# A change to a kernel

A Trainium2 kernel in raw Bass. Each change is traced through the code before it is run; then its result is given, and at the end why.

## The inputs

From the reference program:

~~~python
D_MODEL = 1024
BATCH = 1
SEQ = 512
DEPTH = 1
GRID_W = 64
ATT_HEADS = 8
ATT_KV_HEADS = 2
ATT_HEAD_DIM = 64
ATT_WIDTH = ATT_HEADS * ATT_HEAD_DIM
ATT_KV_WIDTH = ATT_KV_HEADS * ATT_HEAD_DIM
ROPE_AXIS_DIM = ATT_HEAD_DIM // 2
ROPE_THETA = 10000.0
Q_BLOCK = 128
HG_HEADS = 4
HG_F_DIM = 128
HG_I_DIM = 128
HG_F_WIDTH = HG_HEADS * HG_F_DIM
HG_WIDTH = HG_HEADS * HG_I_DIM
HG_CHUNK = 64
MIN_FORGET = 1e-6
N_BRANCHES = 2
N_EXPERTS = 16
EC_CAPACITY_FACTOR = 2
EXPERT_FF = 2048
NORM_EPS = 1e-6
IN_SPLITS = (ATT_WIDTH, ATT_KV_WIDTH, ATT_KV_WIDTH,
             HG_F_WIDTH, HG_F_WIDTH, HG_F_WIDTH,
             HG_WIDTH, HG_WIDTH,
             N_BRANCHES * D_MODEL)
IN_WIDTH = sum(IN_SPLITS)
D_MIX = D_MODEL
C_CONV = D_MIX // 2
C_POOL = D_MIX - C_CONV
CONV_HEADS = 8
CONV_WIDTH = 31
POOL_WINDOWS = (2, 4, 8, 16)
N_POOL_GROUPS = len(POOL_WINDOWS)
POOL_GROUP = C_POOL // N_POOL_GROUPS
D_IN = 2 * C_CONV + C_POOL
RMS_EPS = 1e-6
LN_EPS = 1e-5
def setup_inputs(seed=0):
    out = dict(first_inputs(seed))
    for name, value in second_inputs(seed + 1).items():
        if name != "x":
            out[name + "_2"] = value
    return out
def setup_inputs(seed=0):
    import zlib
    import numpy as np
    out = dict(_drawn_inputs(seed))
    spreads = {}
    factors = {'ada_b': 4.084,
     'norm_mix_w': 8.0,
     'norm_ffn_w': 7.7,
     'q_norm_w': 8.0,
     'k_norm_w': 8.0,
     'hg_norm_w': 8.0,
     'b_in_2': 57.424,
     'b_dw_2': 115.526,
     'ln_b_2': 200.0,
     'g_mix_2': 8.0,
     'ln_g_2': 64.0,
     's_pool_2': 8.0,
     'g_ffn_2': 8.0}
    for name, (base, spread) in spreads.items():
        noise = np.random.default_rng([zlib.crc32(name.encode()), seed]).standard_normal(out[name].shape)
        drawn = base * np.exp(spread * noise) if base else spread * noise
        out[name] = __import__('jax').numpy.asarray(drawn.astype(out[name].dtype))
    for name, factor in factors.items():
        out[name] = (out[name] * factor).astype(out[name].dtype)
    return out
~~~

## The kernel

This version passes the check below. Parts that the changes do not touch are left out, as marked.

~~~python
from contextlib import ExitStack
import numpy as np
import concourse.bass as bass
from concourse import mybir
F32 = mybir.dt.float32
F32R = mybir.dt.float32r
ALU = mybir.AluOpType
ACT = mybir.ActivationFunctionType
AX = mybir.AxisListType.X
S, D, TC = 512, 1024, 4
BASE = 16512
KD = D // 128
NE, CAP, FF = 16, 64, 2048
EPS = 1e-6
LEVELS = (1, 2, 4, 8, 16, 32, 64)
WIN = (2, 4, 8, 16)
FT = 22
CST = {}
_o = 0
for _n, _w in (("ident", 128), ("ones", 128), ("tri", 128), ("bo64", 128), ("rot", 128), ("o128", 128),
               ("o512", 128), ("iota", 64), ("popc", 64), ("ropec", 512), ("ropes", 512), ("eps6", 1), ("eps5", 1),
               ("lev", 128 * 7)):
    CST[_n] = (_o, _w)
    _o += _w
NCST = _o
VEC = {}
# ... lines 27 to 32 left out
NVEC = _o
HEAD = -(-(NCST + NVEC + 900) // 8) * 8 + 2048
W, NR0 = 2048, 6
AR = 52992
class Arena:
    def __init__(self, nc):
        self.parts = []
        for name, start, end in (("stay", 0, HEAD), ("ring", HEAD, HEAD + NR0 * W), ("work", HEAD + NR0 * W, AR)):
            self.parts.append((start, end, nc.alloc_sbuf_tensor_at(name, [128, end - start], F32, offset=BASE + 4 * start)))
    def __getitem__(self, where):
        rows, cols = where
        for start, end, tensor in self.parts:
            if start <= cols.start < end:
                assert cols.stop <= end
                return tensor[rows, cols.start - start:cols.stop - start]
class Queue:
    def __init__(self, name):
        self.name, self.items, self.count, self.seen = name, [], 0, {}
    def wait(self, marks):
        for m in marks:
            if m is not None and self.seen.get(m[0], 0) < m[1]:
                self.seen[m[0]] = m[1]
                self.items.append(("wait", m))
    def do(self, fn, *marks):
        self.wait(marks)
        self.count += 1
        self.items.append(("inc", fn, (self.name, 1)))
        return (self.name, self.count)
    def quiet(self, fn, *marks):
        self.wait(marks)
        self.items.append(("run", fn))
    def dma(self, fn, sem, value, *marks):
        self.wait(marks)
        self.items.append(("inc", fn, (sem, 16)))
        return (sem, value)
    def emit(self, eng, sems):
        for it in self.items:
            if it[0] == "wait":
                eng.wait_ge(sems[it[1][0]], it[1][1])
            elif it[0] == "run":
                it[1](eng)
            else:
                it[1](eng).then_inc(sems[it[2][0]], it[2][1])
def build(nc, t, out):
    with ExitStack() as ctx:
        A = Arena(nc)
        PS = ctx.enter_context(nc.psum_tensor("ps", [128, 8, 512], F32))
        pe, dve, act, pool, sp = (Queue(n) for n in ("pe", "dve", "act", "pool", "sp"))
        dsems = {}
        def load(q, dst, src, sem, *marks):
            dsems[sem] = dsems.get(sem, 0) + 16
            return q.dma(lambda e: e.dma_start(dst, src), sem, dsems[sem], *marks)
        top = [0]
        def take(n):
            o = top[0]
            top[0] += n
            assert top[0] <= AR, top[0]
            return o
        def at(o, n):
            return A[:, o:o + n]
        def part(name, o, n, dtype=F32R):
            return nc.alloc_sbuf_tensor_at(name, [128, n], dtype, offset=BASE + 4 * o)
        def raw(o, dims):
            b = A[:, o:o + 1]
            return bass.AP(b.tensor, b.offset, [b.ap[0]] + [list(d) for d in dims])
        def bank(b, n=512, o=0):
            return PS[:, b, o:o + n]
        o_cst, o_vec = take(NCST), take(NVEC)
        def cst(n):
            return at(o_cst + CST[n][0], CST[n][1])
        def vec(n):
            return at(o_vec + VEC[n][0], VEC[n][1])
        def vcol(n, i):
            return at(o_vec + VEC[n][0] + i, 1)
        ident, ones, tri = cst("ident"), cst("ones"), cst("tri")
        sm = take(900)
        sm_top = [sm]
        def small(n):
            o = sm_top[0]
            sm_top[0] += n
            assert sm_top[0] <= sm + 900
            return o
# ... lines 115 to 128 left out
        def chunk(src, shape):
# ... lines 130 to 142 left out
            c.parts = [(c.ap if len(parts) == 1 else c.ap[:, n * i:n * i + n, :], v) for i, v in enumerate(parts)]
            chunks.append(c)
            return c
        def add_slot(o, marks):
            s = len(ring_o)
            ring_o.append(o)
            slots.append(s)
            last_user[s], uses[s], slot_free[s] = None, 0, tuple(marks)
        def col_chunk(w, n):
            return chunk(w[:, n * 256:(n + 1) * 256].rearrange("(k p) n -> p k n", p=128), (8, 256))
        m_vec = load(act, at(o_vec, NVEC), t["vec"], "l_vec")
        def reuse(lst):
            out = []
            for x in lst:
                out += list(x) if isinstance(x, list) else [x]
            return out
        bfree = {b: [] for b in range(8)}
        def split(src, hi, lo, *marks, free=(), by=dve):
            a = act.do(lambda e: e.activation(hi, src, ACT.Copy), *marks, *free)
            return by.do(lambda e: e.tensor_tensor(lo, src, hi.bitcast(F32), ALU.subtract), a, *marks, *free)
        class Work:
            def __init__(self, start):
                self.o = start
            def take(self, n):
                o = self.o
                self.o += n
                assert self.o <= AR, self.o
                return o
        wk = Work(work)
        hT = wk.take(4096)
        QQ, KK = wk.take(2048), wk.take(2048)
        TTa, TTb = wk.take(2048), wk.take(1024)
        q0 = wk.take(1024)
        PT = wk.take(4096)
        Vp = wk.take(1024)
        qT = wk.take(2048)
        kd = wk.take(1024)
        va = wk.take(512)
# ... lines 181 to 186 left out
        x_o, xs_o = QQ, PT
        assert PT + 4096 <= qT and QQ + 4096 <= PT
        acc_o, adab_o = tmp, PTa
        xv = t["x"].rearrange("b (c p) d -> p (b c) d", p=128)
# ... lines 191 to 202 left out
        b = dve.do(lambda e: e.tensor_tensor(at(lbv, 8), at(lbs, 8), at(lbs, 8), ALU.subtract), b)
        m_lb = dve.do(lambda e: e.tensor_scalar(at(oml, 8), at(lbv, 8), -1.0, 1.0, ALU.mult, ALU.add), b)
        def rms(x, xs, marks, free, scr, scr_marks, part=range(TC)):
            st = small(8)
            outm = []
            for c in part:
                a = act.do(lambda e, c=c: e.activation(at(scr + 1024 * (c % 2), 1024), at(x + 1024 * c, 1024), ACT.Square,
                                                       scale=1.0 / 32, accum_out=at(st + c, 1)),
                           marks[c], *(scr_marks if c == part[0] else ()))
                _, b = rsqrt(at(st + 4 + c, 1), at(st + c, 1), "eps6", a)
                outm.append(dve.do(lambda e, c=c: e.tensor_scalar(at(xs + 1024 * c, 1024), at(x + 1024 * c, 1024),
                                                                  at(st + 4 + c, 1), None, ALU.mult),
                                   b, *(free if c == part[0] else ())))
            return outm
        def rsqrt(dst, src, eps, *marks):
            a = act.do(lambda e: e.activation(dst, src, ACT.Sqrt, bias=cst(eps)), *marks, m_cst)
            return a, dve.do(lambda e: e.reciprocal(dst, dst), a)
        def rsqrt_tile(dst, src, eps, *marks):
            a = act.do(lambda e: e.activation(dst, src, ACT.Ln, bias=cst(eps)), *marks, m_cst)
            return a, act.do(lambda e: e.activation(dst, dst, ACT.Exp, scale=-0.5), a)
        def turn(xs, marks, dst, scale, shift, sc_marks, free, banks, then=None):
            outm = []
            for k in range(KD):
# ... lines 226 to 233 left out
                if k % 2 == 0:
                    m = dve.do(lambda e, k=k, bk=bk: e.tensor_scalar(
                        dst(k), bank(bk), scale(k), shift(k) if shift else None, ALU.mult,
                        *((ALU.add,) if shift else ())), p, *sc_marks, *fr)
                elif shift:
                    m = act.do(lambda e, k=k, bk=bk: e.activation(dst(k), bank(bk), ACT.Identity,
# ... lines 240 to 243 left out
                bfree[bk] = [m]
                outm.append(m)
                if then:
                    then(k, m)
            return outm
        ada_free = [None]
        ada_m = [None]
        def ada_steps(j, acc_o, *marks, add=False):
            for k in range(KD):
                c = chunk(t["ada_w"][k * 128:(k + 1) * 128, j * 2048:(j + 1) * 2048], (1, 2048))
                if k == 0 and not add:
                    m = dve.do(lambda e, c=c: e.tensor_scalar(at(acc_o, 2048), c.ap, at(cact, 1), None, ALU.mult),
                               c.mark, m_c, ada_free[0], *marks)
                else:
                    m = dve.do(lambda e, c=c, k=k: e.scalar_tensor_tensor(
                        out=at(acc_o, 2048), in0=c.ap, scalar=at(cact + k, 1), in1=at(acc_o, 2048),
                        op0=ALU.mult, op1=ALU.add), c.mark, *((m_c, *marks) if k == 0 else (m,)))
                c.released = ada_m[0] = m
                yield
        def ada_cols(acc_o, half, m, m_bias, bk, o):
            for i in range(8):
# ... lines 265 to 275 left out
        def ada_row(acc_o, half, m, m_bias, dst):
            for i in range(2):
                n = half * 1024 + 512 * i
                bk = 2 + i
                pe.quiet(lambda e, n=n, bk=bk: e.matmul(bank(bk), ones, at(acc_o + n, 512), start=True, stop=False),
                         m, m_cst, *bfree[bk])
                p = pe.do(lambda e, n=n, bk=bk: e.matmul(bank(bk), A[0:1, o_cst + CST["ones"][0]:o_cst + CST["ones"][0] + 128],
                                                         A[0:1, adab_o + n:adab_o + n + 512], start=False, stop=True), m_bias)
                r = act.do(lambda e, i=i, bk=bk: e.activation(at(dst + 512 * i, 512), bank(bk), ACT.Copy), p)
                bfree[bk] = [r]
            return p, r
        def scale_shift(bk, o_sh, o_sc, p, wname):
            sh, sc = small(8), small(8)
            m1 = dve.do(lambda e: e.tensor_copy(at(sh, 8), bank(bk, 8, o_sh)), p)
            m2 = dve.do(lambda e: e.scalar_tensor_tensor(out=at(sc, 8), in0=bank(bk, 8, o_sc), scalar=1.0, in1=vec(wname),
                                                         op0=ALU.add, op1=ALU.mult), p, m_vec)
            bfree[bk] = [m2]
            return sh, sc, m2
        for _ in ada_steps(0, acc_o, m_ab, m_zero, add=True):
            pass
        m_xs = rms(x_o, xs_o, [m_x] * 4, (), oatt, ())
# ... lines 297 to 300 left out
        ada_free[0] = p
        m_hT = turn(xs_o, m_xs, lambda k: at(hT + 512 * k, 512), lambda k: at(sc1 + k, 1), lambda k: at(sh1 + k, 1), [m_ss1], (), [0, 1, 2, 3])
        hTk = lambda k: at(hT + 512 * k, 512)
        p_turn = (pe.name, pe.count)
        dbank = [0]
        def next_bank(banks):
            dbank[0] += 1
            return banks[dbank[0] % len(banks)]
        def dense_T(bk, c, j, rhs, marks, nk=8, off=0, release=True):
            for k in range(nk):
                f = lambda e, k=k: e.matmul(bank(bk), c.ap[:, off + k, 128 * j:128 * j + 128], rhs(k),
                                            start=(k == 0), stop=(k == nk - 1))
                mk = [c.mark, marks[k]] + (bfree[bk] if k == 0 else [])
                if k < nk - 1:
                    pe.quiet(f, *mk)
                else:
                    p = pe.do(f, *mk)
            if release:
                c.released = p
            return p
        def dense_tok(bk, c, tc, n, lhs, marks, o=0):
            for k in range(8):
                f = lambda e, k=k: e.matmul(bank(bk, n, o), lhs(k, tc), c.ap[:, k, 0:n], start=(k == 0), stop=(k == 7))
                mk = [c.mark, marks[k]] + (bfree[bk] if k == 0 else [])
                if k < 7:
                    pe.quiet(f, *mk)
                else:
                    p = pe.do(f, *mk)
            c.released = p
            return p
        hT_lhs = lambda k, tc: at(hT + 512 * k + 128 * tc, 128)
        w_in = t["w_in"]
        DB = [0, 1]
        tmp_free = {i: None for i in range(4)}
        ti = [0]
        def tmp_get():
            i = ti[0] % 4
            ti[0] += 1
            return i, tmp + 512 * i
        hg_free = {"QQ": [p_turn], "KK": [p_turn], "TTa": [p_turn], "TTb": [p_turn], "q0": [p_turn], "PT": [p_turn],
                   "V": [p_turn], "sgh": [p_turn]}
        st = {}
        def hg_proj(pr):
            q_m, f_m, k_m = [None] * 2, {}, {}
            c = col_chunk(w_in, 3 + pr)
            for j in range(2):
                bk = next_bank(DB)
                p = dense_T(bk, c, j, hTk, m_hT)
                i, o = tmp_get()
                a = act.do(lambda e, bk=bk, o=o: e.activation(at(o, 512), bank(bk), ACT.Sigmoid), p, tmp_free[i])
                q_m[j] = dve.do(lambda e, bk=bk, o=o, j=j: e.tensor_tensor(at(q0 + 512 * j, 512), at(o, 512), bank(bk), ALU.mult),
                                a, *hg_free["q0"])
                bfree[bk] = [q_m[j]]
                tmp_free[i] = q_m[j]
                yield
            for dr in range(2):
                c = col_chunk(w_in, 5 + 2 * dr + pr)
                for j in range(2):
                    bk = next_bank(DB)
                    p = dense_T(bk, c, j, hTk, m_hT)
                    v = 4 * dr + 2 * pr + j
                    to = TTa + 1024 * (1 - dr) + 512 * j
                    ko = KK + 1024 * dr + 512 * j
                    qo = QQ + 1024 * (1 - dr) + 512 * j
                    a1 = act.do(lambda e, bk=bk, to=to: e.activation(at(to, 512), bank(bk), ACT.Sigmoid), p, *hg_free["TTa"])
                    a2 = act.do(lambda e, bk=bk, ko=ko: e.activation(at(ko, 512), bank(bk), ACT.Sigmoid, scale=-1.0),
                                *hg_free["KK"])
                    bfree[bk] = [a2]
                    b = dve.do(lambda e, to=to, v=v: e.tensor_scalar(at(to, 512), at(to, 512), at(oml + v, 1), at(lbv + v, 1),
                                                                     ALU.mult, ALU.add), a1, m_lb)
                    b = dve.do(lambda e, to=to: e.tensor_scalar(at(to, 512), at(to, 512), 1e-6, None, ALU.max), b)
                    f_m[dr, j] = b
                    k_m[dr, j] = dve.do(lambda e, ko=ko, v=v: e.tensor_scalar(at(ko, 512), at(ko, 512), at(oml + v, 1), None, ALU.mult), a2)
                    st["q1"] = dve.do(lambda e, qo=qo, to=to, j=j: e.tensor_tensor(at(qo, 512), at(q0 + 512 * j, 512), at(to, 512), ALU.mult),
                                      b, q_m[j], *hg_free["QQ"])
                    yield
            c = col_chunk(w_in, 9 + pr)
            for h in range(2):
                bk = next_bank(DB)
                for tc in (2 * h, 2 * h + 1):
                    p = dense_tok(bk, c, tc, 256, hT_lhs, m_hT, 256 * (tc % 2))
                m = act.do(lambda e, bk=bk, h=h: e.activation(at(Vp + 512 * h, 512), bank(bk), ACT.Copy), p, *hg_free["V"])
                bfree[bk] = [m]
                st["v"] = m
                yield
        def hg_gate(pr, banks):
            c = col_chunk(w_in, 11 + pr)
            for j in range(2):
                bk = next_bank(banks)
                p = dense_T(bk, c, j, hTk, m_hT)
                i, o = tmp_get()
                a = act.do(lambda e, bk=bk, o=o: e.activation(at(o, 512), bank(bk), ACT.Sigmoid), p, tmp_free[i])
                m = dve.do(lambda e, bk=bk, o=o, j=j: e.tensor_tensor(at(sgh + 512 * j, 512), at(o, 512), bank(bk), ALU.mult),
                           a, *hg_free["sgh"])
                bfree[bk] = [m]
                tmp_free[i] = m
                st["sgh"] = m
                yield
        gates = {}
        def branch_gates(n):
            s = slots[pos[0] % len(slots)]
            i = slots.index(s)
            slots[:], pos[0] = slots[i + 1:] + slots[:i], 0
            kept[:] = [s]
            rooms = [ring_o[s] + 512 * i for i in range(4)] + [tmp + 512 * i for i in range(4)]
            fr = [last_user[s].released] * 4 + [None] * 4
            for half in range(n):
                for br in range(2):
                    c = col_chunk(w_in, 13 + 4 * br + half)
                    for j in range(2):
                        x = 4 * half + 2 * br + j
                        for k in range(KD):
                            f = lambda e, c=c, j=j, k=k: e.matmul(bank(2), c.ap[:, k, 128 * j:128 * j + 128], hTk(k),
                                                                  start=(k == 0), stop=(k == KD - 1))
                            if k < KD - 1:
                                pe.quiet(f, c.mark, m_hT[k], *bfree[2])
                            else:
                                c.released = p = pe.do(f, m_hT[k])
                            if k in (1, 3, 5):
                                yield
                        a = act.do(lambda e, o=rooms[x]: e.activation(at(o, 512), bank(2), ACT.Sigmoid), p,
                                   fr[x] if x < 4 else tmp_free[x - 4])
                        bfree[2] = [a]
                        gates[2 * half + j, br] = (rooms[x], a)
                        yield
        kept = []
        def level_mask(li):
            return raw(o_cst + CST["lev"][0] + 128 * li, [(0, 4), (1, 128)]).bitcast(mybir.dt.uint32)
        def hg_levels(pr, HB):
            state = st["q1"]
            diag = lambda hh: raw(PT + 2048 * hh, [(640, 4), (1, 128)])
            pt_m = [None] * 2
            for hh in range(2):
                bk = next_bank(HB)
                for c in range(TC):
                    o = 512 * hh + 128 * c
# ... lines 437 to 446 left out
            tn = 1024
            yield
            for li, h in enumerate(LEVELS + (128, 256)):
                if h <= 64:
# ... lines 451 to 454 left out
                    for hh in range(2):
                        bk = next_bank(HB)
                        bks.append((hh, bk))
                        for c in range(TC):
                            o = 512 * hh + 128 * c
# ... lines 460 to 467 left out
                elif h == 128:
                    for hh in range(2):
                        bk = next_bank(HB)
                        for c in range(TC):
                            ic = c ^ 1
# ... lines 473 to 485 left out
                else:
                    for hh in range(2):
                        for dr in range(2):
                            bk = next_bank(HB)
                            for n in range(2):
                                c = 2 * dr + n
# ... lines 492 to 522 left out
                if h <= 64:
                    for hh, bk in bks:
# ... lines 525 to 527 left out
                        bfree[bk] = [pt_m[hh]]
                yield
        def raw_ps(bk, o, dims):
            b = PS[:, bk, o:o + 1]
            return bass.AP(b.tensor, b.offset, [b.ap[0]] + [list(d) for d in dims])
        ohg_m = [None] * 4
        hgt = wk.take(1024)
        KC = wk.take(1024)
        def hg_out(pr, HB):
            for hh in range(2):
                bk, bk2 = next_bank(HB), next_bank(HB)
                for jc in range(TC):
                    f = lambda e, bk=bk, jc=jc, hh=hh: e.matmul(bank(bk), at(Vp + 256 * jc + 128 * hh, 128),
                                                                at(PT + 2048 * hh + 512 * jc, 512), start=(jc == 0), stop=(jc == 3))
                    if jc < 3:
                        pe.quiet(f, st["v"], *st["pt", hh], *bfree[bk])
                    else:
                        p = pe.do(f)
                hg_free["PT"], hg_free["V"] = [p], [p]
                yield
                o = ohg + 512 * (2 * pr + hh)
                a = act.do(lambda e, bk=bk: e.activation(at(hgt, 512), bank(bk), ACT.Square), p, st.get("hgt"), st.get("hgt2"))
                p2 = pe.do(lambda e, bk2=bk2: e.matmul(bank(bk2), cst("o128"), at(hgt, 512), start=True, stop=True), a, *bfree[bk2])
                a2, b = rsqrt_tile(at(hgt + 512, 512), bank(bk2), "eps6", p2, st.get("hgt"))
                bfree[bk2] = [a2]
                b = dve.do(lambda e, bk=bk, o=o: e.scalar_tensor_tensor(out=at(o, 512), in0=bank(bk), scalar=vcol("hgw", 0),
                                                                        in1=at(hgt + 512, 512), op0=ALU.mult, op1=ALU.mult), b, p)
                bfree[bk] = [b]
                st["hgt"] = b
                st["hgt2"] = p2
                ohg_m[2 * pr + hh] = dve.do(lambda e, o=o, hh=hh: e.tensor_tensor(at(o, 512), at(o, 512), at(sgh + 512 * hh, 512), ALU.mult),
                                            b, st["sgh"])
                hg_free["sgh"] = [ohg_m[2 * pr + hh]]
                yield
        q_marks, kd_marks = [None] * 4, [None] * 2
        def head_norm(bk, p, wcol, put):
            i, o = tmp_get()
            i2, o2 = tmp_get()
            a = act.do(lambda e: e.activation(at(o, 512), bank(bk), ACT.Square), p, tmp_free[i])
            yield
            b2 = next_bank(AB)
            p2 = pe.do(lambda e: e.matmul(bank(b2), cst("bo64"), at(o, 512), start=True, stop=True), a, *bfree[b2])
            a2, b = rsqrt_tile(at(o, 512), bank(b2), "eps6", p2)
            bfree[b2] = [a2]
            b = dve.do(lambda e: e.scalar_tensor_tensor(out=at(o2, 512), in0=bank(bk), scalar=wcol, in1=at(o, 512),
                                                        op0=ALU.mult, op1=ALU.mult), b, tmp_free[i2], p)
            bfree[bk] = [b]
            yield
            b3 = next_bank(AB)
            p3 = pe.do(lambda e: e.matmul(bank(b3), cst("rot"), at(o2, 512), start=True, stop=True), b, *bfree[b3])
            r = dve.do(lambda e: e.tensor_tensor(at(o, 512), bank(b3), cst("ropes"), ALU.mult), p3)
            bfree[b3] = [r]
            g = pool.do(lambda e: e.tensor_tensor(at(o2, 512), at(o2, 512), cst("ropec"), ALU.mult), b, p3, m_cst)
            m = put(o, o2, r, g)
            tmp_free[i] = tmp_free[i2] = m
        AB = [4, 5]
        def at_proj():
            for n in range(2):
                c = col_chunk(w_in, n)
                for j in range(2):
                    bk = next_bank(DB)
                    p = dense_T(bk, c, j, hTk, m_hT)
                    yield
                    q = 2 * n + j
                    def put(o, o2, r, g, q=q):
                        q_marks[q] = dve.do(lambda e: e.tensor_tensor(at(qT + 512 * q, 512), at(o, 512), at(o2, 512), ALU.add), r, g, p_turn)
                        return q_marks[q]
                    yield from head_norm(bk, p, vcol("qn", 0), put)
                    yield
            c = col_chunk(w_in, 2)
            bk = next_bank(DB)
            p = dense_T(bk, c, 0, hTk, m_hT)
            def put(o, o2, r, g):
                b = dve.do(lambda e: e.tensor_tensor(at(o2, 512), at(o, 512), at(o2, 512), ALU.add), r, g, p_turn)
                for kv in range(2):
                    for half in range(2):
                        m = act.do(lambda e, kv=kv, half=half: e.activation(
                            A[64 * half:64 * half + 64, kd + 512 * kv:kd + 512 * kv + 512],
                            A[64 * kv:64 * kv + 64, o2:o2 + 512], ACT.Copy), b)
                    kd_marks[kv] = m
                return m
            yield from head_norm(bk, p, vcol("kn", 0), put)
            yield
            bk = next_bank(DB)
            for tc in range(TC):
                for k in range(8):
                    f = lambda e, k=k, tc=tc, bk=bk, c=c: e.matmul(bank(bk, 128, 128 * tc), hT_lhs(k, tc), c.ap[:, k, 128:256],
                                                                   start=(k == 0), stop=(k == 7))
                    if k < 7:
                        pe.quiet(f, m_hT[k], *bfree[bk])
                    else:
                        p = pe.do(f, m_hT[k])
            c.released = p
            st["va"] = act.do(lambda e, bk=bk: e.activation(at(va, 512), bank(bk), ACT.Copy), p, p_turn)
            bfree[bk] = [st["va"]]
            yield
        oatt_m = [None] * 4
        ast = small(4 * 8)
        def attention():
            pfree = [None] * 3
            SB = [3, 4, 5]
            ptfree = None
            steps = [(h, ic) for h in range(8) for ic in range(TC)]
            ready = {}
            pt_done = []
            def scores(n):
                h, ic = steps[n]
                g, po = h // 4, 64 * (h % 2)
                bk, P, so = SB[n % 3], Pb + 512 * (n % 3), ast + 4 * (n % 8)
                qo = qT + 512 * (h // 2) + 128 * ic
                p = pe.do(lambda e: e.matmul(bank(bk), A[po:po + 64, qo:qo + 128], A[po:po + 64, kd + 512 * g:kd + 512 * g + 512],
                                             start=True, stop=True), q_marks[h // 2], kd_marks[g], *bfree[bk])
                b = dve.do(lambda e: e.tensor_reduce(at(so, 1), bank(bk), AX, ALU.max), p)
                b = dve.do(lambda e: e.tensor_scalar(at(so + 1, 1), at(so, 1), -0.125, None, ALU.mult), b)
                a = act.do(lambda e: e.activation(at(P, 512), bank(bk), ACT.Exp, bias=at(so + 1, 1), scale=0.125,
                                                  accum_out=at(so + 2, 1)), b, pfree[n % 3])
                bfree[bk] = [a]
                b = dve.do(lambda e: e.reciprocal(at(so + 3, 1), at(so + 2, 1)), a)
                ready[n] = dve.do(lambda e: e.tensor_scalar(at(P, 512), at(P, 512), at(so + 3, 1), None, ALU.mult), b)
            scores(0)
            yield
            scores(1)
            yield
            for n, (h, ic) in enumerate(steps):
                g, po = h // 4, 64 * (h % 2)
                if n + 2 < len(steps):
                    scores(n + 2)
                    yield
                P = Pb + 512 * (n % 3)
                for jc in range(TC):
                    f = lambda e, P=P, jc=jc: e.transpose(bank(6, 128, 128 * jc), at(P + 128 * jc, 128), ident)
                    if jc < 3:
                        pe.quiet(f, ready[n], *bfree[6])
                    else:
                        p = pe.do(f)
                pfree[n % 3] = p
                m = act.do(lambda e, ic=ic: e.activation(raw(PTa + 128 * ic, [(512, 4), (1, 128)]),
                                                         bank(6).rearrange("p (j i) -> p j i", j=4), ACT.Copy), p, ptfree)
                bfree[6] = [m]
                pt_done.append(m)
                if ic < TC - 1:
                    continue
                yield
                for jc in range(TC):
                    f = lambda e, jc=jc, g=g, po=po: e.matmul(PS[po:po + 64, 7, :], at(va + 128 * jc + 64 * g, 64),
                                                              at(PTa + 512 * jc, 512), start=(jc == 0), stop=(jc == 3))
                    if jc < 3:
                        pe.quiet(f, st["va"], *pt_done, *(bfree[7] if h % 2 == 0 else ()))
                    else:
                        p = pe.do(f)
                ptfree = p
                pt_done = []
                if h % 2:
                    oatt_m[h // 2] = act.do(lambda e, h=h: e.activation(at(oatt + 512 * (h // 2), 512), bank(7), ACT.Copy), p, *m_xs)
                    bfree[7] = [oatt_m[h // 2]]
        def weave(*gens, until=None):
            gens = [g if isinstance(g, tuple) else (g, 1) for g in gens]
            while gens:
                for g in list(gens):
                    for _ in range(g[1]):
                        try:
                            next(g[0])
                        except StopIteration:
                            gens.remove(g)
                            if g[0] is until:
                                return
                            break
        def seq(*gens):
            for g in gens:
                yield from g
        weave(hg_proj(0))
        weave(seq(hg_levels(0, [2, 3, 6, 7]), hg_out(0, [2, 3, 6, 7])), seq(hg_gate(0, DB), at_proj()))
        att, hg = attention(), hg_proj(1)
        weave(hg, (att, 2), until=hg)
        lv, fill = seq(hg_levels(1, DB), hg_out(1, DB)), seq(hg_gate(1, [2]), branch_gates(2))
        weave(fill, lv, fill, att, fill, att, fill)
        mg = QQ
        MBK = [0, 1, 2, 3, 4, 5, 6, 7]
        mg_m = [None] * 8
        mt = [PT + 512 * i for i in range(8)]
        phase_m = [ohg_m[0], ohg_m[1], ohg_m[2], ohg_m[3]] + oatt_m
        hg_end = hg_free["QQ"] + hg_free["PT"] + hg_free["TTa"] + hg_free["q0"]
        acc2 = TTa
        m_ab = load(act, A[0:1, adab_o:adab_o + 2048], t["ada_b"][:, 2048:4096], "l_ab", *oatt_m, (pe.name, pe.count))
        sh2, sc2 = small(8), small(8)
        def modulation(m_ab):
            yield from ada_steps(1, acc2, *hg_end)
            _, m_gate1 = ada_row(acc2, 0, ada_m[0], m_ab, gate1_o)
            p = ada_cols(acc2, 1, ada_m[0], m_ab, 7, 0)
            ada_free[0] = p
            m_shift = dve.do(lambda e: e.tensor_copy(at(sh2, 8), bank(7, 8)), p)
            bfree[7] = [m_shift]
            m_ab = load(act, A[0:1, adab_o:adab_o + 2048], t["ada_b"][:, 4096:6144], "l_ab", p)
            yield from ada_steps(2, acc2)
            p = ada_cols(acc2, 0, ada_m[0], m_ab, 7, 0)
            m_scale = dve.do(lambda e: e.scalar_tensor_tensor(out=at(sc2, 8), in0=bank(7, 8), scalar=1.0, in1=vec("nfw"),
                                                              op0=ALU.add, op1=ALU.mult), p, m_vec)
            bfree[7] = [m_scale]
            p, m_gate2 = ada_row(acc2, 1, ada_m[0], m_ab, gate2_o)
            return m_gate1, m_shift, m_scale, p, m_gate2
        mod, mod_end = modulation(m_ab), None
        def mod_step():
            try:
                next(mod)
            except StopIteration as end:
                return end.value
        for half in range(4):
            if half >= 2:
                c0 = col_chunk(w_in, 13 + half)
                c1 = col_chunk(w_in, 17 + half)
            cols = slice(256 * half, 256 * half + 256)
            cb = chunk([t[n][:, cols].rearrange("(k p) n -> p k n", p=128) for n in ("w_branch_att", "w_branch_hg")], (8, 256))
            for j in range(2):
                d = 2 * half + j
                bb = [4 * (d % 2) + i for i in range(4)]
                fr = hg_end if d < 2 else ()
                if half < 2:
                    (s0, a0), (s1, a1) = gates[d, 0], gates[d, 1]
                else:
                    s0, s1 = mt[4 * (d % 2)], mt[4 * (d % 2) + 1]
                    p0 = dense_T(bb[0], c0, j, hTk, m_hT)
                    a0 = act.do(lambda e, s0=s0, b=bb[0]: e.activation(at(s0, 512), bank(b), ACT.Sigmoid), p0, *hg_end, mg_m[d - 2])
                    bfree[bb[0]] = [a0]
                    p1 = dense_T(bb[1], c1, j, hTk, m_hT)
                    a1 = act.do(lambda e, s1=s1, b=bb[1]: e.activation(at(s1, 512), bank(b), ACT.Sigmoid), p1, mg_m[d - 2])
                    bfree[bb[1]] = [a1]
                p2 = dense_T(bb[2], cb, j, lambda k: at(oatt + 512 * k, 512), oatt_m, nk=4)
                b2 = dve.do(lambda e, s0=s0, b=bb[2]: e.tensor_tensor(at(s0, 512), at(s0, 512), bank(b), ALU.mult), p2, a0)
                bfree[bb[2]] = [b2]
                p3 = dense_T(bb[3], cb, j, lambda k: at(ohg + 512 * k, 512), ohg_m, nk=4, off=4)
                b3 = dve.do(lambda e, s1=s1, b=bb[3]: e.tensor_tensor(at(s1, 512), at(s1, 512), bank(b), ALU.mult), p3, a1)
                bfree[bb[3]] = [b3]
                mg_m[d] = dve.do(lambda e, s0=s0, s1=s1, d=d: e.tensor_tensor(at(mg + 512 * d, 512), at(s0, 512), at(s1, 512), ALU.add),
                                 b2, b3, *fr)
                for _ in range(1 if half < 2 else 3):
# ... lines 763 to 768 left out
        X = hT
        X = AR - 4096
        m_x2 = None
        res_t = PT
        def residual_out(w, lhs, marks, X, xm, gate, gate_m, tmps, t_free, banks, then):
            cs = [col_chunk(w, n) for n in range(4)]
            for h in range(2):
                for n, c in enumerate(cs):
                    bk = next_bank(banks)
                    for tc in (2 * h, 2 * h + 1):
                        p = dense_tok(bk, c, tc, 256, lhs, marks, 256 * (tc % 2))
                    xa = raw(X + 2048 * h + 256 * n, [(1024, 2), (1, 256)])
                    pv = bank(bk).rearrange("p (a n) -> p a n", a=2)
                    if gate is None:
                        m = dve.do(lambda e, xa=xa, pv=pv: e.tensor_tensor(xa, xa, pv, ALU.add), p, *xm)
                        bfree[bk] = [m]
                    else:
# ... lines 786 to 789 left out
                        bfree[bk] = [b]
                        m = dve.do(lambda e, xa=xa, ta=ta: e.tensor_tensor(xa, xa, ta, ALU.add), b, *xm)
                        t_free[i] = m
                then(h, m)
        X = qT
# ... lines 795 to 802 left out
        def first_norm(h, m):
            m_X.extend([m, m])
            m_xs2.extend(rms(X, xs2, [m] * 4, [p_branch], oatt, [p_branch], (2 * h, 2 * h + 1)))
# ... lines 806 to 809 left out
        def logits(k):
            p = None
            for tc in range(TC):
                f = lambda e, tc=tc: e.matmul(bank(4 + tc, 16), at(h2T + 512 * k + 128 * tc, 128),
                                              at(o_vec + VEC["wr"][0] + 16 * k, 16), start=(k == 0), stop=(k == KD - 1))
                if (k, tc) != (KD - 1, TC - 1):
                    pe.quiet(f, m_h2[k], *(bfree[4 + tc] if k == 0 else ()))
                else:
                    p = pe.do(f, m_h2[k])
            return p
        def behind(k, m):
            m_h2.append(m)
            if k >= 2:
                logits(k - 2)
# ... lines 824 to 834 left out
        a = act.do(lambda e: e.activation(at(lg, 64), at(lg, 64), ACT.Exp), b)
        b = dve.do(lambda e: e.tensor_reduce(at(rst + 4, 4), r3(lg), AX, ALU.add), a)
        b = dve.do(lambda e: e.reciprocal(at(rst + 8, 4), at(rst + 4, 4)), b)
        m_aff = dve.do(lambda e: e.tensor_tensor(r3(aff), r3(lg), r16(rst + 8), ALU.mult), b)
# ... lines 839 to 873 left out
        b = dve.do(lambda e: e.scalar_tensor_tensor(out=at(posf, 64), in0=bank(4, 64), scalar=1.0, in1=at(mskT, 64),
                                                    op0=ALU.add, op1=ALU.mult), p, m_msk)
        bfree[4] = [b]
        m_pos = dve.do(lambda e: e.tensor_scalar(at(posf, 64), at(posf, 64), -1.0, None, ALU.add), b)
        route_end = [m_pos, p]
        w1 = Work(xs2 + 4096)
# ... lines 880 to 888 left out
        YE = w2.take(1024)
        OH = [w2.take(256), w2.take(256)]
        OHW = w2.take(512)
        OHWT = w2.take(512)
# ... lines 893 to 903 left out
        def gather(ex):
# ... lines 905 to 922 left out
            for k in range(KD):
                if k >= 4:
                    m = dve.do(lambda e, k=k: e.tensor_scalar(at(xeT[z] + 64 * k, 64), bank(4, 64, 64 * (k - 4)), at(sc2 + k, 1),
                                                              at(sh2 + k, 1), ALU.mult, ALU.add), p, xe_free[z], *route_end)
                    bfree[4] = [m]
                else:
                    m = act.do(lambda e, k=k: e.activation(at(xeT[z] + 64 * k, 64), bank(5, 64, 64 * k), ACT.Identity,
                                                           bias=at(sh2 + k, 1), scale=at(sc2 + k, 1)), p5, xe_free[z], *route_end)
                    bfree[5] = [m]
                xe_m[ex].append(m)
            for c in range(TC):
                one_hot[ex] = dve.do(lambda e, c=c: e.tensor_scalar(
# ... lines 935 to 946 left out
        def combine(ym):
            for tc in range(TC):
                for dh in range(2):
                    bk = 6 + dh
                    p = pe.do(lambda e, tc=tc, dh=dh, bk=bk: e.matmul(
                        bank(bk), at(OHWT + 128 * tc, 128), at(YE + 512 * dh, 512), start=True, stop=True),
                        one_hot["T"], *ym, *bfree[bk])
                    xa = at(X + 1024 * tc + 512 * dh, 512)
                    m = dve.do(lambda e, xa=xa, bk=bk: e.tensor_tensor(xa, xa, bank(bk), ALU.add), p, *m_xs2)
                    bfree[bk] = [m]
                    m_X[tc] = m
            return p
        gather(0)
        ym = pending = None
        for ex in range(NE):
# ... lines 962 to 978 left out
            xe_free[z] = p
            hg = []
            for fb in range(4):
                a = act.do(lambda e, fb=fb: e.activation(A[64:128, sg + 512 * fb:sg + 512 * fb + 512], PS[0:64, fb, :], ACT.Silu),
# ... lines 983 to 986 left out
                bfree[fb] = [m]
                hg.append(m)
            sg_free = [m]
            if ex + 1 < NE:
                gather(ex + 1)
            for fb in range(4):
                bk = 6 + fb % 2
                for q in range(4):
# ... lines 995 to 997 left out
                    if q < 3:
                        pe.quiet(f, hg[fb], *bfree[bk])
                    else:
                        pt = pe.do(f)
# ... lines 1002 to 1019 left out
            for dh in range(2):
                ym.append(dve.do(lambda e, dh=dh, z=z: e.tensor_tensor(
                    A[64 * z:64 * z + 64, YE + 512 * dh:YE + 512 * dh + 512], PS[64 * dh:64 * dh + 64, 4, :],
                    A[64 * dh:64 * dh + 64, gate2_o + 512 * dh:gate2_o + 512 * dh + 512], ALU.mult),
# ... lines 1024 to 1036 left out
        U = w1.take(4 * 542)
# ... lines 1038 to 1049 left out
        m_xs = rms(X, xs3, m_X, end, tp, end)
        m_xn = turn(xs3, m_xs, lambda k: at(xnT + 512 * k, 512), lambda k: vcol("gmix", k), None, [m_vec], end, [0, 1, 2, 3])
        p_t = (pe.name, pe.count)
        xn = lambda k: at(xnT + 512 * k, 512)
# ... lines 1054 to 1058 left out
        def tget():
            i = tn_[0] % 4
            tn_[0] += 1
            return i, tp + 512 * i
        pool_t = [w2.take(544), w2.take(544)]
        DG = w1.take(31 * 128)
# ... lines 1065 to 1070 left out
        def glu(i, cg, ca):
            bg, ba = next_bank([0, 1, 2, 3]), next_bank([0, 1, 2, 3])
            p = dense_T(bg, cg, i % 2, xn, m_xn)
            n, o = tget()
            a = act.do(lambda e: e.activation(at(o, 512), bank(bg), ACT.Sigmoid, bias=vcol("bin", 4 + i)), p, tfree[n])
            bfree[bg] = [a]
            p = dense_T(ba, ca, i % 2, xn, m_xn)
            u_m[i] = dve.do(lambda e: e.scalar_tensor_tensor(
                out=at(U + 542 * i + 30, 512), in0=bank(ba), scalar=vcol("bin", i), in1=at(o, 512),
                op0=ALU.add, op1=ALU.mult), p, a, p_t)
            bfree[ba] = [u_m[i]]
            tfree[n] = u_m[i]
        def conv(*runs):
            for n in range(max(last - first for _, first, last in runs)):
                for i, first, last in runs:
# ... lines 1086 to 1089 left out
                    if k == 0:
                        cv_m[i] = dve.do(lambda e, i=i, u=u, v=v: e.tensor_scalar(v, u, tap(i, 0), vcol("bdw", i), ALU.mult, ALU.add),
                                         u_m[i], pads, p_t)
                    else:
                        cv_m[i] = dve.do(lambda e, i=i, k=k, u=u, v=v: e.scalar_tensor_tensor(
                            out=v, in0=u, scalar=tap(i, k), in1=v, op0=ALU.mult, op1=ALU.add), cv_m[i])
        def pool_in(g, c):
            pool_dense(g, c)
            pool_window(g)
        def pool_dense(g, c):
            bk = next_bank([0, 1, 2, 3])
            po_m[g] = bk, dense_T(bk, c, g % 2, xn, m_xn)
        def pool_window(g):
            bk, p = po_m[g]
            po, w = psb + 528 * g + 16, WIN[g]
            m = act.do(lambda e: e.activation(at(po, 512), bank(bk), ACT.Identity, bias=vcol("bin", 8 + g)), p, *end)
            bfree[bk] = [m]
            cur, h, n = po, 1, 0
            while h < w:
                left, d = w - 2 * h, pool_t[n % 2] + 16
                m = dve.do(lambda e, d=d, left=left, cur=cur, h=h: e.tensor_tensor(
                    at(d - left, 512 + left), at(cur - left, 512 + left), at(cur - left - h, 512 + left), ALU.add), m, padp, *end)
                cur, h, n = d, 2 * h, n + 1
            m = dve.do(lambda e: e.tensor_tensor(at(cur, 16), at(cur, 16), at(o_cst + CST["popc"][0] + 16 * g, 16), ALU.mult), m)
            po_m[g] = dve.do(lambda e: e.scalar_tensor_tensor(
                out=at(po, 512), in0=at(cur, 512), scalar=1.0 / w, in1=at(po, 512), op0=ALU.mult, op1=ALU.subtract), m)
        def pool_out(g):
            bk = next_bank([0, 1, 2, 3])
            p = pe.do(lambda e: e.matmul(bank(bk), at(o_vec + VEC["wpool"][0] + 128 * g, 128), at(psb + 528 * g + 16, 512),
                                         start=True, stop=True), po_m[g], *bfree[bk])
            y_m[4 + g] = act.do(lambda e: e.activation(at(yT_pool + 512 * g, 512), bank(bk), ACT.Copy, scale=vcol("spool", g)), p, *end)
            bfree[bk] = [y_m[4 + g]]
        cg, ca = col_chunk(w2c, 3), col_chunk(w2c, 1)
        glu(3, cg, ca)
        glu(2, cg, ca)
        conv((2, 0, 17))
        cg, ca = col_chunk(w2c, 2), col_chunk(w2c, 0)
        glu(0, cg, ca)
        conv((2, 17, 31), (0, 0, 14))
        glu(1, cg, ca)
        for k in range(31):
            p = pe.do(lambda e, k=k: e.matmul(bank(6), at(DG + 128 * k, 128), at(U + 542 * 3 + k, 512),
                                              start=(k == 0), stop=(k == 30)), u_m[3], pads, dg[k], *bfree[6])
        cv_m[3] = act.do(lambda e: e.activation(at(cv + 1536, 512), bank(6), ACT.Identity, bias=vcol("bdw", 3)), p, p_t)
        bfree[6] = [cv_m[3]]
        conv((0, 14, 31), (1, 0, 17))
        conv((1, 17, 31))
        c = col_chunk(w2c, 5)
        pool_in(3, c)
        pool_in(2, c)
# ... lines 1140 to 1143 left out
        for i in range(4):
            d_m.append(dve.do(lambda e, i=i: e.tensor_tensor(at(cv + 512 * i, 512), at(cv + 512 * i, 512), bank(4), ALU.subtract), p))
            s_m.append(act.do(lambda e, i=i: e.activation(at(tp + 512 * i, 512), at(cv + 512 * i, 512), ACT.Square), d_m[i], *tfree))
        bfree[4] = [d_m[-1]]
        c = col_chunk(w2c, 4)
        pool_in(1, c)
        pool_out(3)
# ... lines 1151 to 1158 left out
        for i in range(4):
            b = dve.do(lambda e, i=i: e.tensor_tensor(at(cv + 512 * i, 512), at(cv + 512 * i, 512), at(rs, 512), ALU.mult), m, s_m[i])
            y_m[i] = act.do(lambda e, i=i: e.activation(at(yT_conv + 512 * i, 512), at(cv + 512 * i, 512), ACT.Silu,
                                                        bias=vcol("lnb", i), scale=vcol("lng", i)), b, p_t)
        pool_window(0)
        pool_out(1)
# ... lines 1165 to 1168 left out
        XH = part("xh", tq + 2048, 4096)
# ... lines 1170 to 1172 left out
        WH = [part(f"wh{i}", wo + 4096 * i, 2048) for i in range(2)]
        WL = [part(f"wl{i}", wo + 4096 * i + 2048, 2048) for i in range(2)]
        XL = part("xl", w2.take(4096), 4096)
# ... lines 1176 to 1179 left out
        def second_norm(h, m):
            m_X2.extend([m, m])
            m_xs.extend(rms(X, xs4, [m] * 4, y_end, scr, y_end, (2 * h, 2 * h + 1)))
# ... lines 1183 to 1188 left out
        def split_chunk(c, by=dve):
            i = wn[0] % 2
            wn[0] += 1
            m = c.released = split(c.flat, WH[i][:, :], WL[i][:, :], c.mark, free=w_free[i], by=by)
            return i, m
# ... lines 1194 to 1206 left out
        def down_chunk(n):
            return chunk(t["w_down_2"][n * 256:(n + 1) * 256, :].rearrange("(k p) n -> p k n", p=128), (2, 1024))
# ... lines 1209 to 1211 left out
        def split_x(k, m):
            nonlocal gate_w
            if k == 0:
                gate_w = split_chunk(col_chunk(t["w_gate_2"], 0), pool)
            m_x3.append(split(hidf[:, 4096 + 512 * k:4608 + 512 * k], XH[:, 512 * k:512 * k + 512], XL[:, 512 * k:512 * k + 512], m, free=end2))
        gate_w = None
        m_xn = turn(xs4, m_xs, lambda k: hidf[:, 4096 + 512 * k:4608 + 512 * k], lambda k: vcol("gffn", k), None, [m_vec], end2,
                    [0, 1, 2, 3], split_x)
        p_t = (pe.name, pe.count)
        up_w = split_chunk(col_chunk(t["w_up_2"], 0))
        for n in range(FT // 2):
            sg_m = [None] * 2
            for j in range(2):
                f_ = 2 * n + j
                o = tq + 512 * (f_ % 4)
                bk = next_bank([0, 1, 2, 3])
                p = dense_3(bk, *gate_w, j)
                sg_m[j] = act.do(lambda e, bk=bk, o=o: e.activation(at(o, 512), bank(bk), ACT.Silu), p, tqf[f_ % 4], *end2)
# ... lines 1230 to 1243 left out
        def hid_parts(n):
            o = 2048 * (n % 2)
            return XH[:, o:o + 1024], XH[:, o + 1024:o + 2048]
        mh_next = split(hidf[:, 0:1024], *hid_parts(0), hm[1], free=[p])
        for n in range(FT // 2):
            i, m = down_w[n % 2]
            z = n % 2
            HH, HL = hid_parts(n)
# ... lines 1252 to 1294 left out
        sems = {n: ctx.enter_context(nc.semaphore(n)) for n in
# ... lines 1296 to 1298 left out
        def _(e):
            sp.emit(e, sems)
        @block.scalar
        def _(e):
            act.emit(e, sems)
        @block.vector
        def _(e):
            dve.emit(e, sems)
        @block.gpsimd
        def _(e):
            pool.emit(e, sems)
        @block.tensor
        def _(e):
            pe.emit(e, sems)
def constants():
    p = np.arange(128)
    c = np.zeros((128, NCST), np.float32)
    def put(n, v):
        c[:, CST[n][0]:CST[n][0] + CST[n][1]] = v
    put("ident", np.eye(128))
# ... lines 1319 to 1346 left out
_BIG = ["ada_w", "w_in", "w_branch_att", "w_branch_hg", "w_out", "w_exp_gate", "w_exp_up", "w_exp_down",
        "w_in_2", "w_out_2", "w_gate_2", "w_up_2", "w_down_2"]
def kernel(**inputs):
# ... lines 1350 to 1355 left out
    def cols(a, k):
        return np.ascontiguousarray(a).reshape(k, 128).T
# ... lines 1358 to 1371 left out
    for n, a in arrays.items():
        feed[f"in_{n}"] = a
        t[n] = nc.dram_tensor(f"in_{n}", a.shape, mybir.dt.from_np(a.dtype), kind="ExternalInput").ap()
    out = nc.dram_tensor("out_0", (1, S, D), F32, kind="ExternalOutput").ap()
# ... lines 1376 to 1379 left out
~~~

## The check

Each version is built for the chip and then run in the instruction-level simulator with its race detector on. The run must end, and the outputs must be finite and agree with the reference within bounds. A version can fail by a data race, a semaphore race, a deadlock, NaN or inf, wrong values, a read of memory that it has not written, or a refusal by the build. The simulator fills memory that was never written with NaN and refuses most reads of bytes that still belong to an earlier tile.

## Change 1, to the kernel above

~~~diff
--- before.py
+++ after.py
@@ -582,22 +582,13 @@
             tmp_free[i] = tmp_free[i2] = m
         AB = [4, 5]
         def at_proj():
-            for n in range(2):
-                c = col_chunk(w_in, n)
-                for j in range(2):
-                    bk = next_bank(DB)
-                    p = dense_T(bk, c, j, hTk, m_hT)
-                    yield
-                    q = 2 * n + j
-                    def put(o, o2, r, g, q=q):
-                        q_marks[q] = dve.do(lambda e: e.tensor_tensor(at(qT + 512 * q, 512), at(o, 512), at(o2, 512), ALU.add), r, g, p_turn)
-                        return q_marks[q]
-                    yield from head_norm(bk, p, vcol("qn", 0), put)
-                    yield
-            c = col_chunk(w_in, 2)
-            bk = next_bank(DB)
-            p = dense_T(bk, c, 0, hTk, m_hT)
-            def put(o, o2, r, g):
+            norms = []
+            def q_put(q):
+                def put(o, o2, r, g):
+                    q_marks[q] = dve.do(lambda e: e.tensor_tensor(at(qT + 512 * q, 512), at(o, 512), at(o2, 512), ALU.add), r, g, p_turn)
+                    return q_marks[q]
+                return put
+            def k_put(o, o2, r, g):
                 b = dve.do(lambda e: e.tensor_tensor(at(o2, 512), at(o, 512), at(o2, 512), ALU.add), r, g, p_turn)
                 for kv in range(2):
                     for half in range(2):
@@ -606,9 +597,17 @@
                             A[64 * kv:64 * kv + 64, o2:o2 + 512], ACT.Copy), b)
                     kd_marks[kv] = m
                 return m
-            yield from head_norm(bk, p, vcol("kn", 0), put)
-            yield
-            bk = next_bank(DB)
+            for n in range(5):
+                if n % 2 == 0:
+                    c = col_chunk(w_in, n // 2)
+                bk = (0, 1, 7)[n % 3]
+                p = dense_T(bk, c, n % 2, hTk, m_hT)
+                for g in norms:
+                    next(g, None)
+                norms.append(head_norm(bk, p, vcol("qn" if n < 4 else "kn", 0), q_put(n) if n < 4 else k_put))
+                next(norms[-1])
+                yield
+            bk = 1
             for tc in range(TC):
                 for k in range(8):
                     f = lambda e, k=k, tc=tc, bk=bk, c=c: e.matmul(bank(bk, 128, 128 * tc), hT_lhs(k, tc), c.ap[:, k, 128:256],
@@ -618,8 +617,13 @@
                     else:
                         p = pe.do(f, m_hT[k])
             c.released = p
+            for g in norms:
+                next(g, None)
             st["va"] = act.do(lambda e, bk=bk: e.activation(at(va, 512), bank(bk), ACT.Copy), p, p_turn)
             bfree[bk] = [st["va"]]
+            yield
+            for g in norms:
+                next(g, None)
             yield
         oatt_m = [None] * 4
         ast = small(4 * 8)
@@ -696,7 +700,7 @@
             for g in gens:
                 yield from g
         weave(hg_proj(0))
-        weave(seq(hg_levels(0, [2, 3, 6, 7]), hg_out(0, [2, 3, 6, 7])), seq(hg_gate(0, DB), at_proj()))
+        weave(seq(hg_levels(0, [2, 3, 6]), hg_out(0, [2, 3, 6])), seq(hg_gate(0, DB), at_proj()))
         att, hg = attention(), hg_proj(1)
         weave(hg, (att, 2), until=hg)
         lv, fill = seq(hg_levels(1, DB), hg_out(1, DB)), seq(hg_gate(1, [2]), branch_gates(2))
~~~

### Trace

1. The hunks in order.
   - `at_proj`: the nested loop over `n`, `j` and the first `put` go. `norms`, `q_put(q)` and `k_put` come in. They touch `q_marks`, `qT` and the `tmp` slots.
   - The five projections (four q, one k) run in one loop over `bk = (0, 1, 7)[n % 3]`. `head_norm` generators are advanced by hand, so several are open together. The V projection takes `bk = 1` instead of `next_bank(DB)`.
   - After the V matmuls, `next(g, None)` runs on all norms before `st["va"]`. One more `yield` and one more round follow.
   - The first pair's `weave`: `hg_levels(0, ...)` and `hg_out(0, ...)` lose bank 7.

2. Stages of `head_norm`. Stage 1 takes two `tmp` slots and puts Square of `bank(bk)` on ACT. Stage 2 issues `p2`, the rsqrt pair and the DVE `scalar_tensor_tensor` that reads `bank(bk)` again, then sets `bfree[bk] = [b]`. Stage 3 issues `p3`, the rope products and `put`, then sets `tmp_free`. The bank is therefore marked free only when stage 2 is traced.

3. Schedule of the new loop, with g0 to g4 for the generators.
   - n=0: dense into bank 0; g0 stage 1.
   - n=1: dense into bank 1; g0 stage 2; g1 stage 1.
   - n=2: dense into bank 7; g0 stage 3; g1 stage 2; g2 stage 1.
   - n=3: dense into bank 0; g1 stage 3; g2 stage 2; g3 stage 1.
   - n=4: dense into bank 1; g2 stage 3; g3 stage 2; g4 stage 1.
   - After V: g3 stage 3; g4 stage 2. After the next yield: g4 stage 3.

4. Do four `tmp` slots suffice with two norms open? `hg_proj(0)` takes two and `hg_gate(0, DB)` two, so g0 gets 0,1 and g1 gets 2,3. Then g2 gets 0,1 at n=2, just after g0 stage 3 set `tmp_free[0]` and `tmp_free[1]`. g3 at n=3 follows g1 stage 3, and g4 at n=4 follows g2 stage 3. Each reuse sees a fresh mark, so the slots hold.

5. Are the closures safe? `q_put(q)` binds q per call, the generators hold their own `o`, `o2`, `bk`, and `dense_T` takes `c` as an argument. `n // 2` gives chunks 0, 0, 1, 1, 2 and `n % 2` gives j = 0, 1, 0, 1, 0, as before. `c.released` for chunk 2 is finally set after V. No stale name appears.

6. Do the q projections reuse banks correctly? Bank 0 at n=3 waits `bfree[0]`, set by g0 stage 2 at n=1. Bank 1 at n=4 waits `bfree[1]`, set by g1 stage 2 at n=2. Bank 7 is used once, and g2 stage 2 records its reader at n=3. Those three reuses are covered.

7. Bank 7 against the other generator: `hg_levels(0, [2, 3, 6])` and `hg_out(0, [2, 3, 6])` no longer touch it, so both sides keep separate banks. `hg_out` needs two banks at a time, and pair 1 runs these functions on the two banks of `DB`. The body of `hg_levels` is partly left out. The bank lists themselves are disjoint.

8. Which bank does the V projection share? For n=4, `(0, 1, 7)[4 % 3]` is index 1, which is bank 1. The next statement is `bk = 1`. So K and V use the same bank with nothing but a `yield` between them. What does V wait for? Its matmuls wait on `m_hT[k]` and `*bfree[1]`. At that moment g4 has only run stage 1, which does not write `bfree`. The list still holds the mark of g1's `scalar_tensor_tensor`, which the K dense already waited for, so `Queue.wait` adds no new wait.

9. First consequence: g4's Square on ACT reads `bank(1)`, columns 0 to 511, waiting on K's `p`. V's matmuls write columns 128·tc to 128·tc+127 for tc 0 to 3, all 512 columns of that bank, on PE. No printed wait makes PE hold for the Square: PE's wait on `a` is attached to `p2`, which g4 stage 2 places after the V matmuls. The Square also queues behind g3's rsqrt pair on ACT, so it can start late. One `hg_levels` step is traced between the two, and an ACT wait inside it could order PE by accident, but those lines are left out. By the printed lines the read and the write are unordered, and the Trainium skill's PSUM page adds that a TensorE write and a ScalarE read on one bank and quadrant at once raise a collision.

10. Second consequence, independent of timing: g4 stage 2's `scalar_tensor_tensor` reads `bank(bk)` with bank 1 after `b`, which follows `p2`. `p2` stands behind the V matmuls on PE, and the Trainium skill's TensorE page states that matmuls complete in program order. So this read gets V's values in place of K's. `start=(k == 0)` overwrites the K product, so keys would be built from V data even if step 9 were ordered by luck.

11. Third: after `b` of g4's rsqrt, DVE reads bank 1 in that instruction while ACT's next item, the `st["va"]` copy, reads bank 1 too, with only `p` and `p_turn` as its waits. Nothing orders those two. The Trainium skill's PSUM page counts ScalarE and VectorE reads of one bank and quadrant as a collision. `bfree[1] = [st["va"]]` also drops g4's `b`, though stage 3's `p3` makes PE wait for that `b` before pair 1's matmuls.

12. The forecast: K's bank is overwritten by V before its norm has finished reading. The values are wrong on every schedule. The run with the race detector should first meet the unordered pair, the ACT Square against the PE V matmul in bank 1, backed by the unordered ACT and DVE accesses of step 11. A data race is the likeliest report, with wrong values next if unseen waits order the Square.

Verdict before the run: it fails with a data race (chance of passing: 3 in 100).

### Result

The version failed with a data race.

~~~text
PsumBankConflict: PSUM bank conflict (core 0): DVE READ(ps) and the earlier Activation READ(ps) both use PSUM bank 1, partitions 0-31, and nothing orders them: the earlier instruction is Activation instruction #57 and engine DVE is only synchronized with Activation instructions through #56.
Prior Instruction I-1113 : ACT Activation out=[dt.float32@work_51_set+20480:[[33960, 128], [1, 512]]] in=[dt.float32@ps_set+512:[[4096, 128], [1, 512]], 0, 1, 0] func=ActivationFunctionType.Copy  update:S[act]++1
Current Instruction I-2240 : DVE TensorScalarPtr wait:S[act]>=52 out=[dt.float32@work_51_set+30208:[[33960, 128], [1, 512]]] in=[dt.float32@ps_set+512:[[4096, 128], [1, 512]], dt.float32@stay_49_set+2963:[[6744, 128], [1, 1]], dt.float32@work_51_set+29696:[[33960, 128], [1, 512]]] op0=AluOpType.mult reverse0=False op1=AluOpType.mult reverse1=False apply_transpose=False is_tensor_scalar_addr=False is_scalar_tensor_tensor=True is_tensor_tensor_scan=False negate_second_output=False  update:S[dve]++1
~~~

## Trying a fix

Step 11, rooted in step 8's shared bank. Activation #57 is the `st["va"]` Copy; the DVE instruction is K's `scalar_tensor_tensor`, whose wait, S[act]>=52, covers Activation only through #56. V needs another bank: 7, whose `bfree` already holds g2's last read.

~~~diff
--- before.py
+++ after.py
@@ -608,5 +608,5 @@
                 next(norms[-1])
                 yield
-            bk = 1
+            bk = 7
             for tc in range(TC):
                 for k in range(8):
~~~

V continues the rotation: K keeps bank 1 until its norm records `bfree[1]`, while V's first matmul waits for g2's read of bank 7. The `st["va"]` copy then shares no bank with g4, and attention's first product into bank 7 waits for that copy. Pair 0's other generator avoids 7, and no space is added. The remaining risk is a hidden fault in the left-out part of `hg_levels` with three banks, which seems small since pair 1 runs on two. Chance of passing: 91 in 100.

The patched version passed the check.

The patched version passed, though it was not run on a chip. The patch cures the fault: V's product no longer lands in the bank that K's norm still has to read. It adds no order beyond need and gives up no part of the change. The printed bank uses show no other place to mend. The three-bank list for `hg_levels`, which the forecast named as a risk, passed with it, but no run tested that hunk alone.

## Why change 1 failed

The deciding rule is the one that step 11 cites: two engines on one PSUM bank and quadrant at the same time collide, reads against reads included. Before the change, `yield from head_norm(...)` finished before V took its bank, so `bfree` held K's last reader. A chip would be harmed: where the two reads overlap in time the collision is an error, and whatever the timing, by the code K's norm multiplies V's product.

The trace in hindsight. The forecast was right that a data race would be reported. Step 8 decided it by finding K and V both in bank 1, and step 11 named the exact reported pair.

Step 12 is false where it says the detector "should first meet the unordered pair, the ACT Square against the PE V matmul": the report was on two reads, by ACT and DVE.

Step 9's pair was not reported in the failing version. It rested on left-out `hg_levels` lines, which may order the Square. Step 10's overwritten keys follow from PE order, but the values were not run to an output. The patched version has none of the three faults, since K stays in bank 1 and V goes to bank 7.

To carry over. When a generator that marks its PSUM bank free only in a later stage is software-pipelined, check for each new user of that bank whether the stage that sets the mark has already been traced.
